# A change to a kernel

A Trainium2 kernel in Tile. Each change is traced through the code before it is run; then its result is given, and at the end why.

## The inputs

From the reference program:

~~~python
D_MODEL = 1024
BATCH = 1
SEQ = 512
DEPTH = 2
CHUNK = 64
N_A_LAYERS = DEPTH // 2
N_B_LAYERS = DEPTH - N_A_LAYERS
A_HEADS = 8
A_HEAD_K = 128
A_HEAD_V = 128
A_QK_WIDTH = A_HEADS * A_HEAD_K
A_V_WIDTH = A_HEADS * A_HEAD_V
A_CONV = 4
A_CONV_WIDTH = 2 * A_QK_WIDTH + A_V_WIDTH
A_IN_WIDTH = 2 * A_QK_WIDTH + 2 * A_V_WIDTH + 2 * A_HEADS
B_HEADS = 16
B_HEAD_DIM = 64
B_WIDTH = B_HEADS * B_HEAD_DIM
LEFT_CHUNKS = 8
BAND = (LEFT_CHUNKS + 1) * CHUNK
REL_CLIP = 256
FFN_DIM = 2816
FFN_CONV = 3
EPS = 1e-6
NEG_INF = -1e30
DEPTH_2 = 1
N_HEADS_SB = 8
HEAD_DIM_SB = 64
D_SB = N_HEADS_SB * HEAD_DIM_SB
N_GROUPS_SGU = 8
GROUP_DIM_SGU = 64
D_SGU = N_GROUPS_SGU * GROUP_DIM_SGU
SGU_CHUNK = 128
Q_BLOCK = 128
IN_WIDTHS = (D_SB, D_SB, D_SB, D_SB, D_SGU, D_SGU, D_SGU, D_MODEL, D_MODEL)
D_IN = 4 * D_SB + 3 * D_SGU + 2 * D_MODEL
_drawn_inputs = setup_inputs
def setup_inputs(seed=0):
    out = dict(first_inputs(seed))
    for name, value in second_inputs(seed + 1).items():
        if name != "x":
            out[name + "_2"] = value
    return out
def setup_inputs(seed=0):
    import zlib
    import numpy as np
    out = dict(_drawn_inputs(seed))
    spreads = {}
    factors = {'a_out_norm': 4.032,
     'kv_norm': 8.0,
     'b_norm': 8.0,
     'b_rel_bias': 5.647,
     'f_norm': 2.693,
     'f_conv_b': 5.509,
     'sgu_ln_g_2': 3.434,
     'sgu_ln_b_2': 3.077,
     'b_spatial_2': 2.938}
    for name, (base, spread) in spreads.items():
        noise = np.random.default_rng([zlib.crc32(name.encode()), seed]).standard_normal(out[name].shape)
        drawn = base * np.exp(spread * noise) if base else spread * noise
        out[name] = __import__('jax').numpy.asarray(drawn.astype(out[name].dtype))
    for name, factor in factors.items():
        out[name] = (out[name] * factor).astype(out[name].dtype)
    return out
~~~

## The kernel

This version passes the check below. Parts that the changes do not touch are left out, as marked.

~~~python
from contextlib import ExitStack
import numpy as np
import concourse.bass as bass
import concourse.tile as tile
from concourse import mybir
F32 = mybir.dt.float32
F32R = mybir.dt.float32r
I32 = mybir.dt.int32
AF = mybir.ActivationFunctionType
ALU = mybir.AluOpType
AX = mybir.AxisListType
P = 128
T = 512
D = 1024
KT = D // P
NC4 = T // P
EPS = 1e-6
NEG = -1e30
A_H = 8
B_H = 16
FF = 2816
FT = FF // P
_VECS = [
    ("a_norm", 8), ("kv_norm", 8), ("b_norm", 8), ("f_norm0", 8), ("f_norm1", 8), ("final_norm", 8),
    ("norm_g_2", 8), ("final_norm_g_2", 8), ("a_out_norm", 1), ("a_A_log", 1), ("a_dt_bias", 1),
    ("a_conv", 24 * 4), ("f_conv0", 44 * 3), ("f_conv1", 44 * 3), ("f_conv_b0", 44), ("f_conv_b1", 44),
]
VOFF = {}
_o = 0
for _n, _w in _VECS:
# ... lines 31 to 46 stand in the diff
        self.tc, self.nc, self.ins, self.out = tc, tc.nc, ins, out
    def weight_blocks(self, names):
        self.worder = list(names)
        self.wnext = 0
        self.wready = {}
    def want(self, key, ahead=2):
        i = self.windex[key]
        while self.wnext < len(self.worder) and self.wnext <= i + ahead:
            self.load_block(self.worder[self.wnext])
            self.wnext += 1
        return self.wready.pop(key)
    def load_block(self, key):
        nc = self.nc
        name, m, k0, nk = key
        src = self.ins[name][m][:, k0 * P:(k0 + nk) * P]
        raw = self.wraw.tile([P, KT * P], F32, tag="raw", name="raw")
        nc.sync.dma_start(out=raw[:, :nk * P], in_=src)
        hi = self.wsp.tile([P, KT * P], F32R, tag="whi", name="whi")
        lo = self.wsp.tile([P, KT * P], F32R, tag="wlo", name="wlo")
        nc.scalar.activation(hi[:, :nk * P], raw[:, :nk * P], AF.Copy)
        nc.vector.tensor_tensor(out=lo[:, :nk * P], in0=raw[:, :nk * P], in1=hi[:, :nk * P].bitcast(F32),
                                op=ALU.subtract)
        self.wready[key] = (hi, lo)
    def gemm(self, name, m, xs):
        nc = self.nc
        ps = self.psg.tile([P, T], F32, tag="g", name="psg")
        nk = len(xs)
        done = 0
        while done < nk:
            n = min(KT, nk - done)
            hi, lo = self.want((name, m, done, n))
            for k in range(n):
                xh, xl = xs[done + k]
                first, last = done + k == 0, done + k == nk - 1
                wh, wl = hi[:, k * P:(k + 1) * P], lo[:, k * P:(k + 1) * P]
                nc.tensor.matmul(ps, wh, xh, start=first, stop=False)
                nc.tensor.matmul(ps, wh, xl, start=False, stop=False)
                nc.tensor.matmul(ps, wl, xh, start=False, stop=last)
            done += n
        return ps
# ... lines 87 to 89 left out
    def rsqrt(self, y, a, t):
        nc = self.nc
        nc.vector.tensor_scalar(out=y.bitcast(I32), in0=a.bitcast(I32), scalar1=-0.5, scalar2=float(0x5f3759df),
                                op0=ALU.mult, op1=ALU.add)
        for _ in range(3):
            nc.vector.tensor_tensor(out=t, in0=y, in1=y, op=ALU.mult)
            nc.vector.scalar_tensor_tensor(out=t, in0=t, scalar=-0.5, in1=a, op0=ALU.mult, op1=ALU.mult)
            nc.vector.scalar_tensor_tensor(out=y, in0=t, scalar=1.5, in1=y, op0=ALU.add, op1=ALU.mult)
    def split(self, src, pool, tag="x", scale=None, bufs=None):
# ... lines 99 to 101 left out
        if scale is None:
            nc.scalar.activation(hi, src, AF.Copy)
            nc.vector.tensor_tensor(out=lo, in0=src, in1=hi.bitcast(F32), op=ALU.subtract)
        else:
            nc.scalar.activation(hi, src, AF.Copy, scale=scale)
            nc.vector.scalar_tensor_tensor(out=lo, in0=src, scalar=scale, in1=hi.bitcast(F32), op0=ALU.mult,
                                           op1=ALU.subtract)
        return hi, lo
    def token_sums(self, sq):
        nc = self.nc
        ps = self.pst.tile([P, T], F32, tag="t", name="pstat")
        for c in range(NC4):
            nc.tensor.matmul(ps[:, c:c + 1], sq[:, c * P:(c + 1) * P], self.ones[:, 0:1], start=True, stop=True)
        return ps[:, 0:NC4]
    def spread(self, col, dst=None):
        nc = self.nc
        ps = self.pst.tile([P, T], F32, tag="t", name="pspread")
        for c in range(NC4):
            dg = self.small.tile([P, P], F32, tag="diag", name="diag")
            nc.vector.tensor_scalar(out=dg, in0=self.ident, scalar1=col[:, c:c + 1], scalar2=None, op0=ALU.mult)
            nc.tensor.matmul(ps[:, c * P:(c + 1) * P], self.ones, dg, start=True, stop=True)
        if dst is None:
            dst = self.rpool.tile([P, T], F32, tag="rb", name="rb")
        nc.scalar.activation(dst, ps, AF.Copy)
        return dst
    def sumsq(self, hs, scales=None):
        nc = self.nc
        acc = None
        for k, h in enumerate(hs):
            sq = self.tmp.tile([P, T], F32, tag="sq", name="sq")
            if scales is None:
                nc.scalar.activation(sq, h, AF.Square)
            else:
                nc.scalar.activation(sq, h, AF.Square, scale=scales[:, k:k + 1])
            if acc is None:
                acc = sq
            else:
                nc.vector.tensor_tensor(out=sq, in0=sq, in1=acc, op=ALU.add)
                acc = sq
        return acc
    def inv_rms(self, acc):
        nc = self.nc
        ps = self.token_sums(acc)
        a = self.small.tile([P, NC4], F32, tag="st", name="st_a")
        y = self.small.tile([P, NC4], F32, tag="st", name="st_y")
        t = self.small.tile([P, NC4], F32, tag="st", name="st_t")
        nc.vector.tensor_scalar(out=a, in0=ps, scalar1=1.0 / D, scalar2=EPS, op0=ALU.mult, op1=ALU.add)
        self.rsqrt(y, a, t)
        return y
    def norm_split(self, hs, g, pool=None):
        return [self.split(h, pool or self.xp, scale=g[:, k:k + 1]) for k, h in enumerate(hs)]
    def setup(self, ctx):
        tc, nc = self.tc, self.nc
        en = ctx.enter_context
        self.const = en(tc.tile_pool(name="const", bufs=1))
        self.hp = en(tc.tile_pool(name="hp", bufs=KT))
        self.wraw = en(tc.tile_pool(name="wraw", bufs=3))
        self.wsp = en(tc.tile_pool(name="wsp", bufs=3))
        self.xp = en(tc.tile_pool(name="xp", bufs=2 * KT))
        self.rpool = en(tc.tile_pool(name="rpool", bufs=2))
        self.small = en(tc.tile_pool(name="small", bufs=6))
        self.tmp = en(tc.tile_pool(name="tmp", bufs=2))
        self.dram = en(tc.tile_pool(name="dram", bufs=1, space=bass.MemoryType.DRAM))
        self.psg = en(tc.tile_pool(name="psg", bufs=3, space=bass.MemoryType.PSUM))
        self.pst = en(tc.tile_pool(name="pst", bufs=5, space=bass.MemoryType.PSUM))
        self.h = [self.load_x(k) for k in range(KT)]
        self.vecs = self.const.tile([P, NVEC], F32, tag="vecs", name="vecs")
        nc.scalar.dma_start(out=self.vecs, in_=self.ins["vecs"])
        cst = self.const.tile([P, 2 * P], F32, tag="cst", name="cst")
        nc.scalar.dma_start(out=cst, in_=self.ins["cst"][:, 0:2 * P])
        self.ident, self.ones = cst[:, 0:P], cst[:, P:2 * P]
    def load_x(self, k):
        t = self.hp.tile([P, T], F32, tag="h", name="h")
        self.nc.sync.dma_start(out=t, in_=self.ins["xT"][k])
        return t
    def chunks(self, t):
        return t.rearrange("p (c i) -> p c i", c=NC4)
    def bc4(self, m):
        return m.unsqueeze(1).to_broadcast([P, NC4, P])
    def conv(self, x, w, taps, out, bias=None):
        nc = self.nc
        wl = w[:, taps - 1:taps]
        if bias is None:
            nc.scalar.activation(out, x, AF.Copy, scale=wl)
        else:
            nc.scalar.activation(out, x, AF.Identity, scale=wl, bias=bias)
        for s in range(1, taps):
            nc.vector.scalar_tensor_tensor(out=out[:, s:], in0=x[:, :T - s], scalar=w[:, taps - 1 - s:taps - s],
                                           in1=out[:, s:], op0=ALU.mult, op1=ALU.add)
    def silu_half(self, out, y, tag="th"):
        nc = self.nc
        th = self.tmp.tile([P, T], F32, tag="th", name="th")
        nc.scalar.activation(th, y, AF.Tanh)
        nc.vector.scalar_tensor_tensor(out=out, in0=th, scalar=1.0, in1=y, op0=ALU.add, op1=ALU.mult)
    def layer_a(self):
# ... lines 197 to 211 stand in the diff
            rb = self.spread(r)
# ... lines 213 to 232 stand in the diff
            nc.vector.tensor_scalar(out=a1, in0=a0, scalar1=1.0, scalar2=None, op0=ALU.add)
            nc.scalar.activation(a3, a1, AF.Ln)
            nc.vector.tensor_scalar(out=a1, in0=a1, scalar1=1.0, scalar2=None, op0=ALU.subtract)
            nc.vector.tensor_scalar(out=a2, in0=a1, scalar1=0.0, scalar2=None, op0=ALU.is_equal)
            nc.vector.tensor_tensor(out=a1, in0=a1, in1=a2, op=ALU.add)
            nc.vector.reciprocal(a1, a1)
            nc.vector.tensor_tensor(out=a3, in0=a3, in1=a1, op=ALU.mult)
            nc.vector.tensor_tensor(out=a3, in0=a3, in1=a2, op=ALU.add)
            nc.vector.tensor_tensor(out=a3, in0=a3, in1=a0, op=ALU.mult)
            nc.vector.scalar_tensor_tensor(out=a3, in0=x, scalar=0.0, in1=a3, op0=ALU.max, op1=ALU.add)
# ... lines 243 to 325 stand in the diff
                nc.vector.tensor_tensor(out=tm, in0=tb[:, 0:m + 1, m:m + 1].to_broadcast([P, m + 1, n]),
                                        in1=ub[:, m:m + 1, m + 1:32].to_broadcast([P, m + 1, n]), op=ALU.mult)
                nc.vector.tensor_tensor(out=tb[:, 0:m + 1, m + 1:32], in0=tb[:, 0:m + 1, m + 1:32], in1=tm,
# ... lines 329 to 463 stand in the diff
            for m in range(KT):
                ps = self.gemm("w_a_out", m, ys)
                self.residual(m, ps)
    def residual(self, m, ps):
        nc = self.nc
        nc.vector.tensor_tensor(out=self.h[m], in0=self.h[m], in1=ps, op=ALU.add)
    def ffn(self, layer):
        tc, nc = self.tc, self.nc
        h = self.h
        with ExitStack() as ctx:
            en = ctx.enter_context
            act = en(tc.tile_pool(name=f"f_act{layer}", bufs=2 * FT))
            ft = en(tc.tile_pool(name=f"f_tmp{layer}", bufs=2))
            cc = en(tc.tile_pool(name=f"f_c{layer}", bufs=1))
            xs = self.norm_split(h, self.vec(f"f_norm{layer}", 0, 8))
            rb = self.spread(self.inv_rms(self.sumsq(h)))
            cw, cb = self.vec(f"f_conv{layer}", 0, 132), self.vec(f"f_conv_b{layer}", 0, 44)
            gw = cc.tile([P, 66], F32, tag="gw", name="gw")
            gb = cc.tile([P, 22], F32, tag="gb", name="gbias")
            nc.vector.tensor_scalar(out=gw, in0=cw[:, :66], scalar1=0.5, scalar2=None, op0=ALU.mult)
            nc.vector.tensor_scalar(out=gb, in0=cb[:, :22], scalar1=0.5, scalar2=None, op0=ALU.mult)
            acts = []
            for f in range(FT):
                ys = []
                for half, w, b, o in ((0, gw, gb, 0), (1, cw, cb, 22)):
                    ps = self.gemm(f"w_up{layer}", f + 22 * half, xs)
                    xr = ft.tile([P, T], F32, tag="xr", name="fxr")
                    nc.vector.tensor_tensor(out=xr, in0=ps, in1=rb, op=ALU.mult)
                    y = ft.tile([P, T], F32, tag=f"y{half}", name="fy")
                    self.conv(xr, w[:, (f + o) * 3:(f + o) * 3 + 3], 3, y, bias=b[:, f + o:f + o + 1])
                    ys.append(y)
                gy, vy = ys
                self.silu_half(gy, gy)
                nc.vector.tensor_tensor(out=gy, in0=gy, in1=vy, op=ALU.mult)
                acts.append(self.split(gy, act, tag="act"))
            for m in range(KT):
                ps = self.gemm(f"w_down{layer}", m, acts)
# ... lines 501 to 506 left out
    def layer_b(self):
        tc, nc = self.tc, self.nc
        h = self.h
        with ExitStack() as ctx:
            en = ctx.enter_context
            px = en(tc.tile_pool(name="b_x", bufs=2 * KT))
            pp = en(tc.tile_pool(name="b_p", bufs=2))
# ... lines 514 to 517 left out
            for pr in range(B_H // 2):
                kT = pp.tile([P, T], F32, tag="k", name="bk")
                ps = self.gemm("w_kv", pr, xk)
                nc.vector.tensor_tensor(out=kT, in0=ps, in1=rb, op=ALU.mult)
                qT = pp.tile([P, T], F32, tag="q", name="bq")
                ps = self.gemm("w_q", pr, xq)
                nc.vector.scalar_tensor_tensor(out=qT, in0=ps, scalar=0.125, in1=rb, op0=ALU.mult, op1=ALU.mult)
                vT = pp.tile([P, T], F32, tag="v", name="bv")
                ps = self.gemm("w_kv", 8 + pr, xk)
# ... lines 527 to 529 left out
                for hh in range(2):
                    hs = slice(64 * hh, 64 * hh + 64)
                    head = 2 * pr + hh
                    rel = self.ins["rel"]
# ... lines 534 to 537 left out
                    for qt in range(NC4):
                        n = (qt + 1) * P
                        pss = self.pst.tile([P, T], F32, tag="t", name="pss")
                        nc.tensor.matmul(pss[:, :n], qT[hs, qt * P:qt * P + P], kT[hs, :n], start=True, stop=True)
                        pe = pp.tile([P, T], F32, tag="pe", name="pe", bufs=4)
                        mx = self.small.tile([P, 1], F32, tag="mx", name="mx")
                        nc.vector.tensor_tensor_reduce(out=pe[:, :n], in0=pss[:, :n], in1=strip[:, :n][:, ::-1],
                                                       scale=-1.0, scalar=3.0e38, op0=ALU.add, op1=ALU.min,
                                                       accum_out=mx)
# ... lines 547 to 564 left out
        ps = self.pst.tile([P, T], F32, tag="t", name="ptok")
# ... lines 566 to 582 left out
    def block2(self):
        tc, nc = self.tc, self.nc
        h = self.h
        with ExitStack() as ctx:
            en = ctx.enter_context
            pp = en(tc.tile_pool(name="c_p", bufs=2))
            cc = en(tc.tile_pool(name="c_c", bufs=1))
# ... lines 590 to 592 left out
            xs = self.norm_split(h, g12)
            r1 = self.inv_rms(self.sumsq(h))
            s2 = self.token_sums(self.sumsq(h, g1))
            a = self.small.tile([P, NC4], F32, tag="st", name="r2a")
            r2 = self.small.tile([P, NC4], F32, tag="st", name="r2")
            t = self.small.tile([P, NC4], F32, tag="st", name="r2t")
# ... lines 599 to 623 left out
            nc.gpsimd.affine_select(out=mdiag, in_=mdiag, pattern=[[-1, P]], base=0, channel_multiplier=1,
                                    compare_op=ALU.is_gt, fill=NEG)
            def project(i, tag, scale=None, bufs=2):
                ps = self.gemm("w_in2", i, xs)
                t = pp.tile([P, T], F32, tag=tag, name=tag, bufs=bufs)
                if scale is None:
                    nc.vector.tensor_tensor(out=t, in0=ps, in1=rb, op=ALU.mult)
                else:
                    nc.vector.scalar_tensor_tensor(out=t, in0=ps, scalar=scale, in1=rb, op0=ALU.mult, op1=ALU.mult)
                return t
            ya = []
            for pr in range(4):
# ... lines 636 to 640 left out
                for hh in range(2):
                    hs = slice(64 * hh, 64 * hh + 64)
                    pt4 = pp.tile([P, NC4, T], F32, tag="pt4", name="pt4c", bufs=2)
                    for qt in range(NC4):
# ... lines 645 to 655 left out
                        nc.vector.tensor_tensor_scan(out=cp[:, :n][:, ::-1], data0=keep[:, :n][:, ::-1],
                                                     data1=zero.to_broadcast([P, n]), initial=1.0, op0=ALU.mult,
# ... lines 658 to 667 left out
            def gelu2(i):
                x = project(i, "sg", bufs=17)
                x2 = self.tmp.tile([P, T], F32, tag="sq", name="x2")
# ... lines 671 to 674 left out
                nc.vector.scalar_tensor_tensor(out=x, in0=x2, scalar=1.0, in1=x, op0=ALU.add, op1=ALU.mult)
                return x
            vs = [gelu2(20 + i) for i in range(4)]
            pmix = [None] * 4
            mixed = [pp.tile([P, T], F32, tag="mx", name="mixed", bufs=4) for _ in range(4)]
            for c in range(NC4):
                pv = self.pst.tile([P, T], F32, tag="t", name="pvt")
                for i in range(4):
                    nc.tensor.transpose(pv[:, i * P:(i + 1) * P], vs[i][:, c * P:(c + 1) * P], self.ident)
                vt = pp.tile([P, T], F32, tag="vt", name="cvt", bufs=1)
                nc.scalar.activation(vt, pv, AF.Copy)
                v3 = vt.rearrange("p (g c) -> p g c", g=8)
                mu = self.small.tile([P, 8], F32, tag="ln", name="mu")
                nc.vector.tensor_reduce(out=mu, in_=v3, op=ALU.add, axis=AX.X)
                nc.vector.tensor_scalar(out=mu, in0=mu, scalar1=1.0 / 64, scalar2=None, op0=ALU.mult)
                nc.vector.tensor_tensor(out=v3, in0=v3, in1=mu.unsqueeze(2).to_broadcast([P, 8, 64]),
                                        op=ALU.subtract)
                sq = self.tmp.tile([P, T], F32, tag="sq", name="lnsq")
                nc.scalar.activation(sq, vt, AF.Square)
                va = self.small.tile([P, 8], F32, tag="ln", name="va")
                nc.vector.tensor_reduce(out=va, in_=sq.rearrange("p (g c) -> p g c", g=8), op=ALU.add, axis=AX.X)
                nc.vector.tensor_scalar(out=va, in0=va, scalar1=1.0 / 64, scalar2=4 * EPS, op0=ALU.mult, op1=ALU.add)
                rs = self.small.tile([P, 8], F32, tag="ln", name="rs")
                rt = self.small.tile([P, 8], F32, tag="ln", name="rst")
                self.rsqrt(rs, va, rt)
                nc.vector.tensor_tensor(out=v3, in0=v3, in1=rs.unsqueeze(2).to_broadcast([P, 8, 64]), op=ALU.mult)
                nc.vector.tensor_tensor(out=vt, in0=vt, in1=lng, op=ALU.mult)
                nc.vector.tensor_tensor(out=vt, in0=vt, in1=lnb, op=ALU.add)
                pm = self.pst.tile([P, T], F32, tag="t", name="pm")
                for i in range(4):
                    for gg in range(2):
                        gi = 2 * i + gg
                        nc.tensor.matmul(pm[64 * gg:64 * gg + 64, i * P:(i + 1) * P], vt[:, gi * 64:gi * 64 + 64],
                                         wsp[:, gi, :], start=True, stop=True)
                for i in range(4):
                    nc.vector.tensor_tensor(out=mixed[i][:, c * P:(c + 1) * P], in0=pm[:, i * P:(i + 1) * P],
                                            in1=bsp[:, i, :], op=ALU.add)
# ... lines 712 to 716 left out
            for lst, base in ((ya, 12), (mixed, 24)):
                for i in range(4):
                    z = project(base + i, "sg", 0.5, bufs=17)
# ... lines 720 to 722 left out
            for i in range(16):
                s = project(28 + i, "sg", bufs=17)
                nc.scalar.activation(s, s, AF.Sigmoid)
                sg.append(s)
# ... lines 727 to 729 left out
            for m in range(KT):
                pa = self.gemm("w_up_a", m, xa)
                nc.vector.tensor_tensor(out=sg[m], in0=sg[m], in1=pa, op=ALU.mult)
                pb = self.gemm("w_up_b", m, xb)
                nc.vector.tensor_tensor(out=sg[8 + m], in0=sg[8 + m], in1=pb, op=ALU.mult)
                nc.vector.tensor_tensor(out=sg[m], in0=sg[m], in1=sg[8 + m], op=ALU.add)
                mg.append(self.split(sg[m], pp, tag="sg", bufs=17))
            for m in range(KT):
                ps = self.gemm("w_out2", m, mg)
                self.residual(m, ps)
    def finish(self):
        nc = self.nc
        rb = self.spread(self.inv_rms(self.sumsq(self.h)))
        g = self.vec("final_norm_g_2", 0, 8)
        for k in range(KT):
            o = self.tmp.tile([P, T], F32, tag="sq", name="fin")
            nc.vector.scalar_tensor_tensor(out=o, in0=self.h[k], scalar=g[:, k:k + 1], in1=rb, op0=ALU.mult,
                                           op1=ALU.mult)
            nc.sync.dma_start(out=self.out[k], in_=o)
    def run(self, phases="A0B1C"):
        order = []
        up = lambda l: [(f"w_up{l}", f + 22 * s, 0, 8) for f in range(FT) for s in range(2)] + [
            (f"w_down{l}", m, k, n) for m in range(KT) for k, n in ((0, 8), (8, 8), (16, 6))]
        for ph in phases:
# ... lines 754 to 761 stand in the diff
            elif ph == "B":
                for pr in range(8):
                    order += [("w_kv", pr, 0, 8), ("w_q", pr, 0, 8), ("w_kv", 8 + pr, 0, 8)]
                order += [("w_b_out", m, 0, 8) for m in range(8)]
            elif ph == "C":
                for pr in range(4):
                    order += [("w_in2", 4 + pr, 0, 8), ("w_in2", pr, 0, 8), ("w_in2", 8 + pr, 0, 8)]
                order += [("w_in2", i, 0, 8) for i in list(range(20, 24)) + list(range(16, 20)) + list(range(12, 16))
                          + list(range(24, 28)) + list(range(28, 44))]
                for m in range(8):
                    order += [("w_up_a", m, 0, 4), ("w_up_b", m, 0, 4)]
                order += [("w_out2", m, 0, 8) for m in range(8)]
        self.weight_blocks(order)
        self.windex = {k: i for i, k in enumerate(order)}
        with ExitStack() as ctx:
            self.setup(ctx)
            for ph in phases:
# ... lines 779 to 782 left out
                elif ph == "C":
                    self.block2()
                    self.finish()
                else:
                    self.ffn(int(ph))
            if phases[-1] != "C":
                for k in range(KT):
                    self.nc.sync.dma_start(out=self.out[k], in_=self.h[k])
def _tiles(w):
    k, m = w.shape
    return np.ascontiguousarray(w.reshape(k // P, P, m // P, P).transpose(2, 1, 0, 3)).reshape(m // P, P, k)
def _cols(v, taps=None):
    if taps is None:
        return v.reshape(-1, P).T
    return v.reshape(taps, -1, P).transpose(2, 1, 0).reshape(P, -1)
def layout(i):
    g = {k: np.asarray(v) for k, v in i.items()}
    d = {}
    d["xT"] = np.ascontiguousarray(g["x"][0].T).reshape(KT, P, T)
    vecs = np.zeros((P, NVEC), np.float32)
# ... lines 803 to 822 left out
    d["cst"] = host_consts()
    wa = g["a_w_in"][0]
    d["w_a_in"] = _tiles(wa[:, :4096])
    ba = np.zeros((D, P), np.float32)
    ba[:, 0:8] = wa[:, 4096:4104]
    ba[:, 32:40] = wa[:, 4104:4112]
    d["w_ba"] = _tiles(ba)
# ... lines 830 to 833 left out
    idx = np.clip(np.arange(640) - 127, -256, 256) + 256
    d["rel"] = np.ascontiguousarray(g["b_rel_bias"][0][:, idx])
# ... lines 836 to 838 left out
    d["w_sp"] = np.ascontiguousarray(g["w_spatial_2"][0].transpose(2, 0, 1))
# ... lines 840 to 860 left out
~~~

## The check

Each version is built for the chip and then run in the instruction-level simulator with its race detector on. The run must end, and the outputs must be finite and agree with the reference within bounds. A version can fail by a data race, a semaphore race, a deadlock, NaN or inf, wrong values, a read of memory that it has not written, or a refusal by the build. The simulator fills memory that was never written with NaN and refuses most reads of bytes that still belong to an earlier tile. Tile gives a tile its slot at its first write; tiles of one tag take their slots in the order in which the code first writes them, while other ready work may be reordered; a deadlock over slots is found when the kernel is built. The race detector takes semaphore waits and drains, with what follows from them, as order. Queue order serves between TensorE's matmuls and transposes, except in the row-tile case below; on another engine it does not order a compute instruction's write after an earlier compute instruction's read, whatever the distance. It also counts as data races, when nothing orders them, two engines on one PSUM bank and 32-partition quadrant, reads included; two matmuls from different row tiles of one tiling mode into one bank and quadrant; and two Pool instructions in which different Q7 cores both read or both write the same 16 partitions, the cores being counted from each operand's start partition. A wait on an engine's compute instruction covers its earlier compute instructions. Most reads of SBUF or PSUM bytes last written under another tensor's name are refused, padding included.

## Change 1, to the kernel above

~~~diff
--- before.py
+++ after.py
@@ -31,16 +31,12 @@
     VOFF[_n] = (_o, _w)
     _o += _w
 NVEC = _o
-CW = 5 * P + T
+CW = 2 * P + T
 def host_consts():
     c = np.zeros((P, CW), np.float32)
     c[:, 0:P] = np.eye(P)
     c[:, P:2 * P] = 1.0
-    j, i = np.arange(P)[:, None], np.arange(P)[None, :]
-    c[:, 2 * P:3 * P] = (j <= i)
-    c[:, 3 * P:4 * P] = (j // 64 == i // 64) & (j // 32 < i // 32)
-    c[:, 4 * P:5 * P] = (j // 64 < i // 64)
-    c[:, 5 * P:] = (np.arange(T) % P != 0)[None, :]
+    c[:, 2 * P:] = (np.arange(T) % P != 0)[None, :]
     return c
 class Kernel:
     def __init__(self, tc, ins, out):
@@ -197,15 +193,17 @@
         tc, nc = self.tc, self.nc
         h = self.h
         vec = self.vec
+        cs_ = [slice(c * P, (c + 1) * P) for c in range(NC4)]
         with ExitStack() as ctx:
             en = ctx.enter_context
             pq = en(tc.tile_pool(name="a_p", bufs=1))
             ptmp = en(tc.tile_pool(name="a_tmp", bufs=2))
             col = en(tc.tile_pool(name="a_col", bufs=1))
-            cst = col.tile([P, CW - 2 * P], F32, tag="acst", name="acst")
-            nc.scalar.dma_start(out=cst, in_=self.ins["cst"][:, 2 * P:])
-            self.causal, self.m32, self.m64 = cst[:, 0:P], cst[:, P:2 * P], cst[:, 2 * P:3 * P]
-            self.chunkm = cst[:, 3 * P:]
+            def big(tag, bufs, pool=pq):
+                t = pool.tile([P, T], F32, tag=tag, name=tag, bufs=bufs)
+                return t
+            chunkm = col.tile([P, T], F32, tag="chunkm", name="chunkm")
+            nc.scalar.dma_start(out=chunkm, in_=self.ins["cst"][:, 2 * P:])
             g = vec("a_norm", 0, 8)
             xs = self.norm_split(h, g)
             r = self.inv_rms(self.sumsq(h))
@@ -213,20 +211,16 @@
             cw = col.tile([P, 24 * 4], F32, tag="cw", name="cw")
             nc.vector.tensor_scalar(out=cw, in0=vec("a_conv", 0, 96), scalar1=0.5, scalar2=None, op0=ALU.mult)
             ps = self.gemm("w_ba", 0, xs)
-            ba = ptmp.tile([P, T], F32, tag="kg", bufs=2, name="ba")
+            ba, cmp_ = big("dt", 3, ptmp), big("dt", 3, ptmp)
+            u0, u1, u2, u3 = big("rr", 2, ptmp), big("rr", 2, ptmp), big("rt", 2, ptmp), big("rt", 2, ptmp)
             nc.vector.tensor_tensor(out=ba[:40], in0=ps[:40], in1=rb[:40], op=ALU.mult)
-            cmp_ = ptmp.tile([P, T], F32, tag="ke", bufs=2, name="cmp")
             nc.gpsimd.memset(cmp_, 0.0)
-            u0 = ptmp.tile([P, T], F32, tag="rr", bufs=2, name="u0")
             nc.scalar.activation(u0[:8], ba[:8], AF.Exp, scale=-1.0)
             nc.vector.tensor_scalar(out=u0[:8], in0=u0[:8], scalar1=1.0, scalar2=None, op0=ALU.add)
             nc.vector.reciprocal(cmp_[:8], u0[:8])
             s_ = slice(32, 40)
             x = ba[s_]
             nc.vector.tensor_scalar(out=x, in0=x, scalar1=vec("a_dt_bias")[s_], scalar2=None, op0=ALU.add)
-            u1 = ptmp.tile([P, T], F32, tag="rt", bufs=1, name="u1")
-            u2 = ptmp.tile([P, T], F32, tag="ux", bufs=1, name="u2")
-            u3 = ptmp.tile([P, T], F32, tag="qt", bufs=1, name="u3")
             a0, a1, a2, a3 = u0[s_], u1[s_], u2[s_], u3[s_]
             nc.vector.scalar_tensor_tensor(out=a0, in0=x, scalar=-1.0, in1=x, op0=ALU.mult, op1=ALU.min)
             nc.scalar.activation(a0, a0, AF.Exp)
@@ -243,83 +237,82 @@
             na = col.tile([P, 1], F32, tag="na", name="na")
             nc.scalar.activation(na[s_], vec("a_A_log")[s_], AF.Exp)
             nc.vector.tensor_scalar(out=a3, in0=a3, scalar1=na[s_], scalar2=-1.0, op0=ALU.mult, op1=ALU.mult)
-            nc.vector.tensor_tensor_scan(out=cmp_[s_], data0=self.chunkm[s_], data1=a3, initial=0.0, op0=ALU.mult,
+            nc.vector.tensor_tensor_scan(out=cmp_[s_], data0=chunkm[s_], data1=a3, initial=0.0, op0=ALU.mult,
                                          op1=ALU.add)
             gd = self.dram.tile([A_H, T], F32, tag="gd", name="gd")
             nc.scalar.dma_start(out=gd, in_=cmp_[s_])
             pc = self.pst.tile([P, T], F32, tag="t", name="pc")
-            for c in range(NC4):
-                nc.tensor.transpose(pc[:, c * P:(c + 1) * P], cmp_[:, c * P:(c + 1) * P], self.ident)
-            beta = col.tile([P, A_H, NC4], F32, tag="beta", name="beta")
-            gcol = col.tile([P, A_H, NC4], F32, tag="gcol", name="gcol")
+            for cs in cs_:
+                nc.tensor.transpose(pc[:, cs], cmp_[:, cs], self.ident)
+            def ctile(name):
+                t = col.tile([P, A_H, NC4], F32, tag=name, name=name)
+                return t
+            beta, gcol, ngcol, glast, ssq, rk, nk, brk, kend, egl, tt = [ctile(n) for n in (
+                "beta", "gcol", "ngcol", "glast", "ssq", "rk", "nk", "brk", "kend", "egl", "ctmp")]
             pcv = pc.rearrange("p (c h) -> p h c", c=NC4)
             nc.vector.tensor_copy(beta, pcv[:, 0:8, :])
             nc.vector.tensor_copy(gcol, pcv[:, 32:40, :])
-            glast = col.tile([P, A_H, NC4], F32, tag="glast", name="glast")
-            ssq = col.tile([P, A_H, NC4], F32, tag="ssq", name="ssq")
+            nc.vector.tensor_scalar(out=ngcol, in0=gcol, scalar1=-1.0, scalar2=None, op0=ALU.mult)
             def decay(hd):
-                gb = ptmp.tile([P, T], F32, tag="gb", name="gb", bufs=2)
+                gb = big("gb", 2, ptmp)
                 nc.scalar.dma_start(out=gb, in_=gd[hd:hd + 1, :].to_broadcast([P, T]))
-                dt = ptmp.tile([P, T], F32, tag="dt", name="dt")
-                for c in range(NC4):
-                    cs = slice(c * P, (c + 1) * P)
-                    nc.vector.tensor_scalar(out=dt[:, cs], in0=gb[:, cs], scalar1=gcol[:, hd, c:c + 1], scalar2=0.0,
-                                            op0=ALU.subtract, op1=ALU.min)
-                nc.scalar.activation(dt, dt, AF.Exp)
+                dt = big("dt", 3, ptmp)
+                for c, cs in enumerate(cs_):
+                    nc.scalar.activation(dt[:, cs], gb[:, cs], AF.Exp, bias=ngcol[:, hd, c:c + 1])
                 return gb, dt
             def project(i, tag, bufs, pool=pq):
                 ps = self.gemm("w_a_in", i, xs)
-                xr = ptmp.tile([P, T], F32, tag="xr", name="xr")
+                xr = big("xr", 2, ptmp)
                 nc.vector.tensor_tensor(out=xr, in0=ps, in1=rb, op=ALU.mult)
-                y = pool.tile([P, T], F32, tag=tag, name=tag, bufs=bufs)
+                y = big(tag, bufs, pool)
                 self.conv(xr, cw[:, i * 4:(i + 1) * 4], 4, y)
                 self.silu_half(y, y)
                 return y
             ks, us = [], []
             for hd in range(A_H):
-                k = project(8 + hd, "k", 8)
+                k = project(8 + hd, "k", 10)
                 ks.append(k)
                 gb, dt = decay(hd)
                 pg = self.pst.tile([P, T], F32, tag="t", name="pg")
-                for c in range(NC4):
-                    cs = slice(c * P, (c + 1) * P)
+                for cs in cs_:
                     nc.tensor.matmul(pg[:, cs], k[:, cs], k[:, cs], start=True, stop=True)
-                u = pq.tile([P, T], F32, tag="u", name="u", bufs=9)
-                nc.vector.tensor_tensor(out=u, in0=dt, in1=pg, op=ALU.mult)
+                u = big("u", 9)
+                nc.vector.scalar_tensor_tensor(out=u, in0=dt, scalar=1.0, in1=pg, op0=ALU.min, op1=ALU.mult)
                 us.append(u)
-                nc.vector.tensor_copy(glast[:, hd, :], gb[:, P - 1::P])
+                nc.gpsimd.tensor_scalar(out=glast[:, hd, :], in0=gb[:, P - 1::P], scalar1=1.0, scalar2=0.0,
+                                        op0=ALU.mult, op1=ALU.add)
                 dg = self.tmp.tile([P, T], F32, tag="sq", name="dg")
-                nc.vector.tensor_tensor(out=self.chunks(dg), in0=self.chunks(u), in1=self.bc4(self.ident), op=ALU.mult)
+                nc.gpsimd.affine_select(out=self.chunks(dg), in_=self.chunks(u), pattern=[[0, NC4], [1, P]], base=0,
+                                        channel_multiplier=-1, compare_op=ALU.is_equal, fill=0.0)
                 nc.vector.tensor_reduce(out=ssq[:, hd, :], in_=self.chunks(dg), op=ALU.add, axis=AX.X)
-            def ctile(name):
-                t = col.tile([P, A_H, NC4], F32, tag=name, name=name)
-                return t
             nc.vector.tensor_scalar(out=ssq, in0=ssq, scalar1=EPS, scalar2=None, op0=ALU.add)
-            rk, nk, brk, keg, kend, egl, tt = [ctile(n) for n in ("rk", "nk", "brk", "keg", "kend", "egl", "ctmp")]
             self.rsqrt(rk, ssq, tt)
-            nc.vector.tensor_tensor(out=nk, in0=ssq, in1=rk, op=ALU.mult)
             nc.vector.tensor_tensor(out=tt, in0=rk, in1=rk, op=ALU.mult)
             nc.vector.tensor_tensor(out=brk, in0=tt, in1=beta, op=ALU.mult)
+            nc.vector.tensor_tensor(out=nk, in0=ssq, in1=rk, op=ALU.mult)
             nc.vector.tensor_tensor(out=tt, in0=glast, in1=gcol, op=ALU.subtract)
             nc.scalar.activation(kend, tt, AF.Exp)
             nc.scalar.activation(egl, glast, AF.Exp)
-            nc.scalar.activation(keg, gcol, AF.Exp)
             s1 = self.dram.tile([A_H, NC4, 4, 32, 32], F32, tag="s1", name="s1")
             for hd in range(A_H):
                 u = us[hd]
-                for c in range(NC4):
-                    cs = slice(c * P, (c + 1) * P)
-                    nc.vector.tensor_scalar(out=u[:, cs], in0=u[:, cs], scalar1=brk[:, hd, c:c + 1], scalar2=None,
-                                            op0=ALU.mult)
+                for c, cs in enumerate(cs_):
+                    if hd % 2:
+                        nc.scalar.activation(u[:, cs], u[:, cs], AF.Copy, scale=brk[:, hd, c:c + 1])
+                    else:
+                        nc.vector.tensor_scalar(out=u[:, cs], in0=u[:, cs], scalar1=brk[:, hd, c:c + 1], scalar2=None,
+                                                op0=ALU.mult)
                 for b in range(4):
                     nc.scalar.dma_start(out=s1[hd, :, b].rearrange("c j i -> j c i"),
                                         in_=self.chunks(u)[32 * b:32 * b + 32, :, 32 * b:32 * b + 32])
-            ub = pq.tile([P, 32, 32], F32, tag="ub", name="ub", bufs=1)
+            ubt = pq.tile([P, 2, T], F32, tag="kv", name="ubt", bufs=3)
+            tbt = pq.tile([P, 2, T], F32, tag="kv", name="tbt", bufs=3)
+            ub = ubt.rearrange("p a (b i) -> p (a b) i", i=32)
+            tb = tbt.rearrange("p a (b i) -> p (a b) i", i=32)
             nc.scalar.dma_start(out=ub, in_=s1.rearrange("h c b j i -> (h c b) j i"))
-            tb = pq.tile([P, 32, 32], F32, tag="tb", name="tb", bufs=1)
             tx = pq.tile([P, 256], F32, tag="tx", name="tx", bufs=1)
-            nc.gpsimd.memset(tb, 0.0)
-            nc.gpsimd.memset(tb.rearrange("p a b -> p (a b)")[:, 0::33], 1.0)
+            nc.gpsimd.memset(tbt, 0.0)
+            nc.gpsimd.memset(tbt.rearrange("p a b -> p (a b)")[:, 0::33], 1.0)
             for m in range(31):
                 n = 31 - m
                 tm = tx[:, 0:(m + 1) * n].rearrange("p (a b) -> p a b", b=n)
@@ -329,135 +322,143 @@
                                         op=ALU.subtract)
             s2 = self.dram.tile([A_H, NC4, 4, 32, 32], F32, tag="s2", name="s2")
             nc.scalar.dma_start(out=s2.rearrange("h c b j i -> (h c b) j i"), in_=tb)
+            x32, x64 = big("x32", 1), big("x64", 1)
+            nc.gpsimd.memset(x32, 0.0)
+            nc.gpsimd.memset(x64, 0.0)
             def inverse(hd):
-                u = us[hd]
-                rr = ptmp.tile([P, T], F32, tag="rr", bufs=2, name="rr")
+                u = self.chunks(us[hd])
+                v32, v64 = self.chunks(x32), self.chunks(x64)
+                rr = big("rr", 2, ptmp)
                 nc.gpsimd.memset(rr, 0.0)
                 for b in range(4):
                     nc.scalar.dma_start(out=self.chunks(rr)[32 * b:32 * b + 32, :, 32 * b:32 * b + 32],
                                         in_=s2[hd, :, b].rearrange("c j i -> j c i"))
-                rt = ptmp.tile([P, T], F32, tag="rt", bufs=1, name="rt")
+                for b in (0, 64):
+                    nc.vector.tensor_copy(v32[b:b + 32, :, b + 32:b + 64], u[b:b + 32, :, b + 32:b + 64])
+                nc.scalar.activation(v64[0:64, :, 64:P], u[0:64, :, 64:P], AF.Copy)
+                rt = big("rt", 2, ptmp)
                 nc.vector.transpose(rt, rr)
-                for lev, mask in enumerate((self.m32, self.m64)):
-                    x = ptmp.tile([P, T], F32, tag="ux", bufs=1, name="ux")
-                    nc.vector.tensor_tensor(out=self.chunks(x), in0=self.chunks(u), in1=self.bc4(mask), op=ALU.mult)
+                for lev, xx in enumerate((x32, x64)):
                     pq1 = self.pst.tile([P, T], F32, tag="t", name="pq1")
-                    for c in range(NC4):
-                        cs = slice(c * P, (c + 1) * P)
-                        nc.tensor.matmul(pq1[:, cs], x[:, cs], rt[:, cs], start=True, stop=True)
-                    qt = ptmp.tile([P, T], F32, tag="qt", bufs=1, name="qt")
+                    for cs in cs_:
+                        nc.tensor.matmul(pq1[:, cs], xx[:, cs], rt[:, cs], start=True, stop=True)
+                    qt = big("qt", 1, ptmp)
                     nc.scalar.activation(qt, pq1, AF.Copy)
                     pr = self.pst.tile([P, T], F32, tag="t", name="pr")
-                    for c in range(NC4):
-                        cs = slice(c * P, (c + 1) * P)
+                    for cs in cs_:
                         nc.tensor.matmul(pr[:, cs], qt[:, cs], rr[:, cs], start=True, stop=True)
                     if lev == 0:
                         pt = self.pst.tile([P, T], F32, tag="t", name="pt")
-                        for c in range(NC4):
-                            cs = slice(c * P, (c + 1) * P)
+                        for cs in cs_:
                             nc.tensor.matmul(pt[:, cs], rr[:, cs], qt[:, cs], start=True, stop=True)
                         nc.vector.tensor_tensor(out=rt, in0=rt, in1=pt, op=ALU.subtract)
                         nc.vector.tensor_tensor(out=rr, in0=rr, in1=pr, op=ALU.subtract)
                     else:
-                        ti = pq.tile([P, T], F32, tag="u", name="ti", bufs=9)
+                        ti = big("u", 9)
                         nc.vector.tensor_tensor(out=ti, in0=rr, in1=pr, op=ALU.subtract)
                 return ti
-            qs, vs = [], []
-            for hd in range(A_H):
-                qs.append(project(hd, "q", 8))
-                vs.append(project(16 + hd, "h", KT, self.hp))
-            zw = []
-            ys = []
-            for hd in range(A_H):
-                ti = inverse(hd)
+            qs, vs = {}, {}
+            def qv(hd):
+                qs[hd] = project(hd, "q", 6)
+                vs[hd] = project(16 + hd, "h", KT, self.hp)
+            def prep(hd):
                 k, q, v = ks[hd], qs[hd], vs[hd]
-                gb, dt = decay(hd)
+                gb, at = decay(hd)
                 pa = self.pst.tile([P, T], F32, tag="t", name="pa")
-                for c in range(NC4):
-                    cs = slice(c * P, (c + 1) * P)
+                for cs in cs_:
                     nc.tensor.matmul(pa[:, cs], k[:, cs], q[:, cs], start=True, stop=True)
-                at = ptmp.tile([P, T], F32, tag="at", bufs=1, name="at")
-                nc.vector.tensor_tensor(out=self.chunks(dt), in0=self.chunks(dt), in1=self.bc4(self.causal),
-                                        op=ALU.mult)
-                nc.vector.tensor_tensor(out=at, in0=dt, in1=pa, op=ALU.mult)
-                pqt = self.pst.tile([P, T], F32, tag="t", name="pqt")
-                for c in range(NC4):
-                    cs = slice(c * P, (c + 1) * P)
-                    nc.tensor.transpose(pqt[:, cs], q[:, cs], self.ident)
-                sqq = self.small.tile([P, NC4], F32, tag="st", name="sqq")
-                junk = self.tmp.tile([P, T], F32, tag="sq", name="junk")
-                for c in range(NC4):
-                    cs = slice(c * P, (c + 1) * P)
-                    nc.scalar.activation(junk[:, cs], pqt[:, cs], AF.Square, accum_out=sqq[:, c:c + 1])
+                nc.vector.scalar_tensor_tensor(out=at, in0=at, scalar=1.0, in1=pa, op0=ALU.min, op1=ALU.mult)
+                nc.gpsimd.affine_select(out=self.chunks(at), in_=self.chunks(at), pattern=[[0, NC4], [1, P]], base=0,
+                                        channel_multiplier=-1, compare_op=ALU.is_ge, fill=0.0)
                 pk = self.pst.tile([P, T], F32, tag="t", name="pk")
+                for cs in cs_:
+                    nc.tensor.transpose(pk[:, cs], k[:, cs], self.ident)
                 pv = self.pst.tile([P, T], F32, tag="t", name="pv")
-                for c in range(NC4):
-                    cs = slice(c * P, (c + 1) * P)
-                    nc.tensor.transpose(pk[:, cs], k[:, cs], self.ident)
+                for cs in cs_:
                     nc.tensor.transpose(pv[:, cs], v[:, cs], self.ident)
-                kg = ptmp.tile([P, T], F32, tag="kg", bufs=2, name="kg")
-                ke = ptmp.tile([P, T], F32, tag="ke", bufs=2, name="ke")
-                vt = ptmp.tile([P, T], F32, tag="vt", bufs=1, name="vt")
-                for c in range(NC4):
-                    cs = slice(c * P, (c + 1) * P)
-                    nc.scalar.activation(kg[:, cs], pk[:, cs], AF.Copy, scale=keg[:, hd, c:c + 1])
+                kv = pq.tile([P, 2, T], F32, tag="kv", name="kv", bufs=3)
+                ke, vt = kv[:, 0], kv[:, 1]
+                for c, cs in enumerate(cs_):
                     nc.vector.tensor_scalar(out=ke[:, cs], in0=pk[:, cs], scalar1=kend[:, hd, c:c + 1], scalar2=None,
                                             op0=ALU.mult)
                     nc.scalar.activation(vt[:, cs], pv[:, cs], AF.Copy, scale=nk[:, hd, c:c + 1])
+                pqt = self.pst.tile([P, T], F32, tag="t", name="pqt")
+                for cs in cs_:
+                    nc.tensor.transpose(pqt[:, cs], q[:, cs], self.ident)
+                sqq = self.small.tile([P, NC4], F32, tag="sqq", name="sqq", bufs=3)
+                for c, cs in enumerate(cs_):
+                    nc.scalar.activation(pqt[:, cs], pqt[:, cs], AF.Square, accum_out=sqq[:, c:c + 1])
                 nc.scalar.activation(gb, gb, AF.Exp)
                 nc.vector.tensor_tensor(out=q, in0=q, in1=gb, op=ALU.mult)
-                state = None
-                ob = ptmp.tile([P, T], F32, tag="ob", bufs=1, name="ob")
-                ms = self.small.tile([P, NC4], F32, tag="st", name="ms")
-                for c in range(NC4):
-                    cs = slice(c * P, (c + 1) * P)
-                    pd = self.pst.tile([P, 4, P], F32, tag="t", name="pd")
-                    if state is not None:
-                        nc.tensor.matmul(pd[:, 0], kg[:, cs], ti[:, cs], start=True, stop=True)
-                        wt = ptmp.tile([P, P], F32, tag="wt", name="wt")
-                        nc.vector.tensor_scalar(out=wt, in0=pd[:, 0], scalar1=-1.0, scalar2=None, op0=ALU.mult)
-                    nc.tensor.matmul(pd[:, 1], ti[:, cs], vt[:, cs], start=True, stop=state is None)
-                    if state is not None:
-                        nc.tensor.matmul(pd[:, 1], wt, state, start=False, stop=True)
-                    vr = ptmp.tile([P, P], F32, tag="vr", name="vr")
-                    nc.vector.tensor_scalar(out=vr, in0=pd[:, 1], scalar1=brk[:, hd, c:c + 1], scalar2=None,
-                                            op0=ALU.mult)
-                    if state is not None:
-                        nc.tensor.matmul(pd[:, 2], q[:, cs], state, start=True, stop=False)
-                    nc.tensor.matmul(pd[:, 2], at[:, cs], vr, start=state is None, stop=True)
-                    if c < NC4 - 1:
-                        nc.tensor.matmul(pd[:, 3], ke[:, cs], vr, start=True, stop=True)
-                        ns = ptmp.tile([P, P], F32, tag="state", name="ns", bufs=4)
-                        if state is None:
-                            nc.vector.tensor_copy(ns, pd[:, 3])
-                        else:
-                            nc.vector.scalar_tensor_tensor(out=ns, in0=state, scalar=egl[:, hd, c:c + 1],
-                                                           in1=pd[:, 3], op0=ALU.mult, op1=ALU.add)
-                        state = ns
-                    junk2 = self.small.tile([P, P], F32, tag="diag", name="junk2")
-                    nc.scalar.activation(junk2, pd[:, 2], AF.Square, accum_out=ms[:, c:c + 1])
-                    nc.vector.tensor_copy(ob[:, cs], pd[:, 2])
+                nc.vector.tensor_tensor(out=k, in0=k, in1=gb, op=ALU.mult)
+                ob = big("ob", 2, ptmp)
+                ms = self.small.tile([P, NC4], F32, tag="ms", name="ms", bufs=3)
+                return dict(hd=hd, k=k, q=q, at=at, ke=ke, vt=vt, sqq=sqq, ob=ob, ms=ms, state=None)
+            def chain(w, c):
+                hd, cs, state = w["hd"], cs_[c], w["state"]
+                pd = self.pst.tile([P, 4, P], F32, tag="t", name="pd")
+                vin = w["vt"][:, cs]
+                if state is not None:
+                    nc.tensor.matmul(pd[:, 0], w["k"][:, cs], state, start=True, stop=True)
+                    vi = ptmp.tile([P, P], F32, tag="vi", name="vi", bufs=2)
+                    nc.vector.tensor_tensor(out=vi, in0=vin, in1=pd[:, 0], op=ALU.subtract)
+                    vin = vi
+                nc.tensor.matmul(pd[:, 1], w["ti"][:, cs], vin, start=True, stop=True)
+                vr = ptmp.tile([P, P], F32, tag="vr", name="vr", bufs=3)
+                nc.vector.tensor_scalar(out=vr, in0=pd[:, 1], scalar1=brk[:, hd, c:c + 1], scalar2=None, op0=ALU.mult)
+                if c < NC4 - 1:
+                    nc.tensor.matmul(pd[:, 3], w["ke"][:, cs], vr, start=True, stop=True)
+                    ns = ptmp.tile([P, P], F32, tag="state", name="ns", bufs=4)
+                    if state is None:
+                        nc.vector.tensor_copy(ns, pd[:, 3])
+                    else:
+                        nc.vector.scalar_tensor_tensor(out=ns, in0=state, scalar=egl[:, hd, c:c + 1], in1=pd[:, 3],
+                                                       op0=ALU.mult, op1=ALU.add)
+                    w["state"] = ns
+                if state is not None:
+                    nc.tensor.matmul(pd[:, 2], w["q"][:, cs], state, start=True, stop=False)
+                nc.tensor.matmul(pd[:, 2], w["at"][:, cs], vr, start=state is None, stop=True)
+                nc.scalar.activation(w["ob"][:, cs], pd[:, 2], AF.Copy)
+                nc.scalar.activation(pd[:, 2], pd[:, 2], AF.Square, accum_out=w["ms"][:, c:c + 1])
+            def finish(w):
+                ob = w["ob"]
                 fa = self.small.tile([P, NC4], F32, tag="st", name="fa")
                 fy = self.small.tile([P, NC4], F32, tag="st", name="fy")
                 ft = self.small.tile([P, NC4], F32, tag="st", name="ft")
-                nc.vector.tensor_scalar(out=fa, in0=sqq, scalar1=EPS, scalar2=EPS * P, op0=ALU.add, op1=ALU.mult)
-                nc.vector.scalar_tensor_tensor(out=fa, in0=ms, scalar=1.0 / P, in1=fa, op0=ALU.mult, op1=ALU.add)
+                nc.vector.tensor_scalar(out=fa, in0=w["sqq"], scalar1=EPS, scalar2=EPS * P, op0=ALU.add, op1=ALU.mult)
+                nc.vector.scalar_tensor_tensor(out=fa, in0=w["ms"], scalar=1.0 / P, in1=fa, op0=ALU.mult, op1=ALU.add)
                 self.rsqrt(fy, fa, ft)
-                for c in range(NC4):
-                    cs = slice(c * P, (c + 1) * P)
+                for c, cs in enumerate(cs_):
                     nc.vector.tensor_scalar(out=ob[:, cs], in0=ob[:, cs], scalar1=fy[:, c:c + 1], scalar2=None,
                                             op0=ALU.mult)
                 po = self.pst.tile([P, T], F32, tag="t", name="po")
-                for c in range(NC4):
-                    cs = slice(c * P, (c + 1) * P)
+                for cs in cs_:
                     nc.tensor.transpose(po[:, cs], ob[:, cs], self.ident)
-                ps = self.gemm("w_a_in", 24 + hd, xs)
-                z = pq.tile([P, T], F32, tag="k", name="z", bufs=8)
+                ps = self.gemm("w_a_in", 24 + w["hd"], xs)
+                z = big("k", 10)
                 nc.vector.scalar_tensor_tensor(out=z, in0=ps, scalar=0.5, in1=rb, op0=ALU.mult, op1=ALU.mult)
                 self.silu_half(z, z)
                 nc.vector.scalar_tensor_tensor(out=z, in0=z, scalar=vec("a_out_norm"), in1=po, op0=ALU.mult,
                                                op1=ALU.mult)
-                ys.append(z)
+                return z
+            for hd in range(4):
+                qv(hd)
+            ys = []
+            for p0 in range(0, A_H, 2):
+                ws = []
+                for hd in (p0, p0 + 1):
+                    ti = inverse(hd)
+                    w = prep(hd)
+                    w["ti"] = ti
+                    ws.append(w)
+                for c in range(NC4):
+                    for w in ws:
+                        chain(w, c)
+                for hd in (p0 + 4, p0 + 5):
+                    if hd < A_H:
+                        qv(hd)
+                for w in ws:
+                    ys.append(finish(w))
             ys = [self.split(y, self.xp) for y in ys]
             for m in range(KT):
                 self.h[m] = self.load_x(m)
@@ -754,8 +755,11 @@
             if ph == "A":
                 order.append(("w_ba", 0, 0, 8))
                 order += [("w_a_in", 8 + i, 0, 8) for i in range(8)]
-                order += [("w_a_in", i + o, 0, 8) for i in range(8) for o in (0, 16)]
-                order += [("w_a_in", 24 + i, 0, 8) for i in range(8)]
+                order += [("w_a_in", i + o, 0, 8) for i in range(4) for o in (0, 16)]
+                for p0 in range(0, 8, 2):
+                    if p0 < 4:
+                        order += [("w_a_in", i + o, 0, 8) for i in (p0 + 4, p0 + 5) for o in (0, 16)]
+                    order += [("w_a_in", 24 + i, 0, 8) for i in (p0, p0 + 1)]
                 order += [("w_a_out", m, 0, 8) for m in range(8)]
             elif ph in "01":
                 order += up(int(ph))
~~~

### Trace

1. Hunks in order.
 - `CW` shrinks to 2P+T; mask columns are dropped and the chunk row moves to column 2P.
 - `layer_a` head: `big` allocator; `chunkm` replaces `acst`.
 - Gate scratch moves to tags dt (3), rr (2), rt (2).
 - `ngcol` is added, `keg` dropped; `decay` becomes an Exp with bias and no clamp.
 - Phase one: k bufs 10, min inside the multiply, `glast` and `dg` on Pool.
 - `u` scaling alternates ACT and DVE; `ub`/`tb` move to tag kv (3).
 - `inverse` uses persistent `x32`, `x64`.
 - The head loop becomes `qv`/`prep`/`chain`/`finish` over pairs.
 - Weight order is rewritten.

2. Constants. `c[:, 2 * P:]` is T wide and `chunkm` is [P, T], loaded from `[:, 2 * P:]`: 512 columns on both sides. `ident` and `ones` keep columns 0 to 2P. The scan reads `chunkm[s_]` and `a3`, both starting at partition 32, so the quadrants agree.

3. Gate scratch. Is anything read before it is written? `ba[:40]` is written and rows 0-7 and 32-39 are read. `cmp_` is memset over all 128 rows before its transposes. `u0`..`u3` are read only in rows written. Later users of these slots write in full: `rr` by memset, `rt` by transpose, `dt` by four column slices.

4. Decay. Before: exp(min(g_i - g_j, 0)). After: `AF.Exp, bias=ngcol`, then `scalar=1.0, in1=pg, op0=ALU.min, op1=ALU.mult`. Since exp is monotone, min(exp(d),1) equals exp(min(d,0)). On the diagonal d is g - g, exact in the fused multiply-add, as the transpose and the DMA carry the same bits.
 For j > i, d is positive and, over a 128-token chunk, may pass 88, so the Exp can give +inf. The next reader takes min(inf, 1) = 1, and no product sees the inf. Neither `at` nor `u` carries it on. The magnitudes of `a_A_log` and `a_dt_bias` are not printed, so whether an inf arises, and whether a transient one is refused, stays open as the residual risk.

5. Pool operations. `glast` takes `gb[:, P - 1::P]`, four values, SBUF to SBUF. The `dg` select has value i - p with `is_equal`, keeping the diagonal; its input `u` is SBUF. The `at` select keeps i - p >= 0, which is the old mask (j <= i). No operand is PSUM, which Pool could not reach. All start at partition 0, so each Q7 core keeps its own 16 rows.

6. `ub`/`tb`. [P,2,512] seen as `(a b) i` with i = 32 gives 32 by 32. `[:, 0::33]` on 1024 elements gives indices 0, 33, .., 1023: the 32 diagonal places. kv slots: `ubt` 1, `tbt` 2, kv of head 0 slot 3, head 1 takes slot 1 once the substitution loop has ended, head 2 slot 2 after the `s2` DMA. None of those waits depends on the later tile.

7. `x32`/`x64`. The old m32 is rows 0-31 × cols 32-63 and rows 64-95 × cols 96-127; the copies for b = 0 and 64 write just those. m64 is rows 0-63 × cols 64-127, as the ACT copy writes. The zeros elsewhere come from one memset and are never overwritten. Could head 1's copies overtake head 0's matmul reads? These are tracked tiles with a write after a read across engines, so a wait is generated.

8. Slots by hand.
 - k (10): eight keys, z0 and z1 in slots 9 and 10; z2 and z3 take keys 0 and 1, last read in pair 0's chain. The last pair holds eight z.
 - q (6): heads 0-3, then 4 and 5; heads 6 and 7 need q0 and q1, done in pair 0.
 - u (9): ti0 in slot 9, ti1 in us[0]'s slot after `inverse(0)`, and so on.
 - state (4): two heads, old and new; chain(w0,2) reuses w0's first state, whose last reader is chain(w0,1)'s `pd[:, 2]` matmul, earlier in code.
 - dt: two `at` live, three slots. ob: two per pair, the first pair's finished before the next pair's first write.
 - PSUM: 3 + 5 banks, unchanged; `inverse` holds three at most.
 No cycle appears.

9. Weight order. Code: w_ba; keys 8-15; 0,16,1,17,2,18,3,19; pair 0 then 4,20,5,21 and z 24,25; pair 2 then 6,22,7,23 and 26,27; then 28-31. The printed `order` gives the same list, so `want` never pops a missing key.

10. Chain algebra. Old: tiᵀvt - tiᵀ(kg·state). New: `vi` = vt - (k·e^g)ᵀstate, then tiᵀvi; equal. `k` is multiplied by exp(gb) after the `pa` matmuls and `pk` transposes, and phase one finished with it. `sqq` comes from `pqt`, transposed before `q` is scaled.

11. One bank holds `pd[:, 0..3]`. As the Trainium skill's PSUM page states, a start matmul clears the bits of the whole bank and quadrants it writes. Does a start fall inside the open group? Order is pd0, pd1, pd3, then pd2 start, then pd2 accumulate: nothing lies between the last two. Could the q·state matmul run before pd3? The code puts `vr`'s read of pd1 and `ns`'s read of pd3 before it, and same-bank pairs of two engines are serialised in code order. At c = 0 pd2 is a single start matmul; at c = 3 there is no pd3.

12. In-place PSUM work on ACT. `ob` copies `pd[:, 2]`, then Square overwrites it: a write after a read on one engine, which queue order does not cover for the detector. The same holds for `activation(gb, gb, AF.Exp)` after the `dt` reads. Tile records WAR dependencies per tile access and emits the waits. The output is fp32, legal for ScalarE in PSUM by the skill's PSUM page.

13. Space, in 2 KiB tiles: before, 29 in `a_p` and 18 in `a_tmp`; after, 33 (k 10, u 9, q 6, kv 6, two x) and 14: 47 both times. `wt`/`vr` 2 KiB becomes `vi`/`vr` 2.5 KiB; constants fall by 1.5 KiB; tags `sqq` and `ms` add a few hundred bytes at most. Column tiles stay at eleven. Net, this layer does not grow.

14. Weighing. No certain fault was found. The riskiest new access is the unclamped Exp, closed for values by `op0=ALU.min` before any product; next is the ACT rewrite of `pd[:, 2]`, closed by Tile's WAR tracking. The version is expected to pass, with a transient inf as the main alternative.

Verdict before the run: it passes the check (chance of passing: 79 in 100).

### Result

The version produced NaN or inf.

~~~text
NonfiniteError: dt.float32@gb_519_set:[[512, 128], [1, 128]]_acted has 93 nonfinite elements, 0.567626953125%
~~~

## Trying a fix

Step 4 found this. The message names `gb`, read in [128, 128] slices by decay's `AF.Exp, bias=ngcol`: 93 of 16384 results are nonfinite, 0.5676%. The check inspects the activation's own output, before `op0=ALU.min`. A repair must clamp the exponent before `AF.Exp`, which covers both callers.

~~~diff
--- before.py
+++ after.py
@@ -259,5 +259,7 @@
                 dt = big("dt", 3, ptmp)
                 for c, cs in enumerate(cs_):
-                    nc.scalar.activation(dt[:, cs], gb[:, cs], AF.Exp, bias=ngcol[:, hd, c:c + 1])
+                    nc.vector.tensor_scalar(out=dt[:, cs], in0=gb[:, cs], scalar1=ngcol[:, hd, c:c + 1], scalar2=0.0,
+                                            op0=ALU.add, op1=ALU.min)
+                nc.scalar.activation(dt, dt, AF.Exp)
                 return gb, dt
             def project(i, tag, bufs, pool=pq):
~~~

`op1=ALU.min` with 0.0 keeps every exponent at or below zero, so `AF.Exp` stays within 0 to 1 and the later min with 1.0 changes nothing. No tile, slot or byte is added; the four DVE writes and the in-place Exp are tracked accesses. The other Exp inputs, `gb`, `glast` and `glast - gcol`, are not positive beyond rounding. The remaining risk is a fault in the paired chain that the early stop hid. Chance of passing: 86 in 100.

The patched version passed the check.

The run confirms that clamping the exponent clears the refusal; the patched version was not run on a chip. For the check this is a cure. It gives up the subtraction fused into the Exp's `bias=ngcol`, which returns to VectorE, and leaves both `op0=ALU.min` redundant. "The other Exp inputs, `gb`, `glast` and `glast - gcol`" is incomplete: `ba[:8]`, `a0` and `a_A_log` also feed an Exp.

## Why change 1 failed

The rule comes from the check: its failure list has "NaN or inf", and here it is applied to the activation's own output, so a later min does not excuse an earlier inf. Before the change, `op0=ALU.subtract, op1=ALU.min` against 0.0 bounded every exponent, masked elements included. By the code's arithmetic min(inf, 1) is 1 in both readers, so no harm on a chip follows (not run).

On a chip. Only the checker objects to this; by the code and the pages no harm to the result on a chip follows (not run).

The trace in hindsight. Step 4 reached the place and did not follow it: "whether an inf arises, and whether a transient one is refused, stays open as the residual risk". The run settled both halves. The exact magnitude was not printed, but g falls over each 128-token chunk and nothing in the new line bounds the difference, which called for a failure by inf as the leading forecast. Step 14 instead let a later min close an earlier Exp.

The counts of step 13 hold: 29 + 18 and 33 + 14 tiles, eleven column tiles, 1.5 KiB of constants. Step 12 puts the write after a read in `nc.scalar.activation(gb, gb, AF.Exp)` on one engine. In the patched version `decay` reads `gb` on VectorE, so that order now crosses engines, and Tile's tracking supplies the wait there too.

To carry over. When a change moves a clamp from before an Exp to after it, bound the exponent over every element computed, masked ones included, because this check refuses an inf in an intermediate even where the next instruction would remove it.
